# A change to a kernel

A Trainium2 kernel in raw Bass. Each change is traced through the code before it is run; then its result is given, and at the end why.

## The inputs

From the reference program:

~~~python
D_MODEL = 2048
BATCH = 1
SEQ = 256
DEPTH = 1
PLE_DIM = 256
MIX_WIDTH = D_MODEL
LRU_WIDTH = MIX_WIDTH // 2
LRU_BLOCKS = 16
LRU_BLOCK_DIM = LRU_WIDTH // LRU_BLOCKS
CONV_WIDTH = 4
LRU_C = 8.0
HEAD_DIM = 64
N_HEADS = (MIX_WIDTH - LRU_WIDTH) // HEAD_DIM
N_KV = 4
HEADS_PER_KV = N_HEADS // N_KV
KV_W = N_KV * HEAD_DIM
CMP_LEN = 32
CMP_STRIDE = 16
CMP_HIDDEN = 256
SEL_BLOCK = 64
N_SELECT = 16
N_LOCAL_FORCED = 2
WINDOW = 512
Q_BLOCK = 128
SEL_Q_CHUNK = 32
N_BUCKETS = 32
MAX_DISTANCE = 128
D_FF = 4 * D_MODEL
NORM_EPS = 1e-6
NEG_INF = -1e30
FORCE_SCORE = 1e4
IN_SIZES = (LRU_WIDTH, LRU_WIDTH, N_HEADS * HEAD_DIM, KV_W, KV_W, KV_W, KV_W, KV_W, KV_W, 3 * N_HEADS)
IN_DIM = sum(IN_SIZES)
SPLIT_POINTS = tuple(int(v) for v in np.cumsum(IN_SIZES)[:-1])
D_MIX = D_MODEL
MLSTM_WIDTH = D_MIX // 2
MLSTM_HEADS = 4
MLSTM_HEAD_DIM = MLSTM_WIDTH // MLSTM_HEADS
MLSTM_CHUNK = 128
S5_WIDTH = D_MIX - MLSTM_WIDTH
S5_GROUP = 16
S5_GROUPS = S5_WIDTH // S5_GROUP
def setup_inputs(seed=0):
    out = dict(first_inputs(seed))
    for name, value in second_inputs(seed + 1).items():
        if name != "x":
            out[name + "_2"] = value
    return out
def setup_inputs(seed=0):
    import zlib
    import numpy as np
    out = dict(_drawn_inputs(seed))
    spreads = {}
    factors = {'lru_ba': 8.0,
     'lru_bx': 7.535,
     'cmp_pe_k': 4.124,
     's5_lambda_re_2': 64.0,
     's5_lambda_im_2': 29.616,
     's5_log_dt_2': 35.8,
     's5_b_re_2': 39.456,
     's5_b_im_2': 40.736,
     's5_c_re_2': 39.72,
     's5_c_im_2': 37.76}
    for name, (base, spread) in spreads.items():
        noise = np.random.default_rng([zlib.crc32(name.encode()), seed]).standard_normal(out[name].shape)
        drawn = base * np.exp(spread * noise) if base else spread * noise
        out[name] = __import__('jax').numpy.asarray(drawn.astype(out[name].dtype))
    for name, factor in factors.items():
        out[name] = (out[name] * factor).astype(out[name].dtype)
    return out
~~~

## The kernel

This version passes the check below. Parts that the changes do not touch are left out, as marked.

~~~python
from collections import namedtuple
from contextlib import ExitStack
import math
import numpy as np
import concourse.bass as bass
from concourse import mybir
F32 = mybir.dt.float32
F32R = mybir.dt.float32r
BF16 = mybir.dt.bfloat16
U32 = mybir.dt.uint32
ALU = mybir.AluOpType
ACT = mybir.ActivationFunctionType
AX = mybir.AxisListType
P = 128
SEQ = 256
TT = SEQ // P
D = 2048
KT = D // P
# ... lines 19 to 27 left out
D_FF = 4 * D
# ... lines 29 to 38 left out
SLOTS = 4
# ... lines 40 to 57 left out
for _name, _n in (("ident", P), ("ones", P), ("tri", P), ("causal", P), ("iota", P), ("time", SEQ), ("any", TT)):
    CONST[_name] = (sum(n for _, n in CONST.values()), _n)
NCONST = sum(n for _, n in CONST.values())
Group = namedtuple("Group", "parts banks before of units half")
# ... lines 62 to 64 left out
    def up(self, signal=None):
        s = self.steps if signal is None else signal
        self.raised[s.name] = self.raised.get(s.name, 0) + 1
        self.now = s, self.raised[s.name]
        return s, 1
def build(nc, A, out):
    with ExitStack() as ctx:
# ... lines 72 to 77 left out
        raw = sb("raw", P, SLOTS, HALF)
# ... lines 79 to 88 left out
        sq_total = work[:, 1024:1536]
        rstd_lru = work[:, 1280:1536]
        rstd_tok = work[:, 444:446]
        psum = ctx.enter_context(nc.psum_tensor("psum", [P, 8, 512], F32))
# ... lines 93 to 107 left out
        ident, ones = con("ident"), con("ones")
# ... lines 109 to 120 left out
        def two(v):
            return v.rearrange("p (a t) -> p a t", a=2)
        slot_in = [sem(f"slot{i}_in") for i in range(SLOTS)]
        hi_made, lo_made = sem("hi_made"), sem("lo_made")
        unit_done = sem("unit_done")
        gemm_act, gemm_dve, half_out = sem("gemm_out_act"), sem("gemm_out_dve"), sem("half_out")
        sq_made, sq_added, sq_summed = sem("sq_made"), sem("sq_added"), sem("sq_summed")
# ... lines 128 to 168 left out
        units, turn, groups = [], [], []
# ... lines 170 to 172 left out
        def plan(src, width=HALF, split=True):
            units.append((src, width, split))
            turn.append(turns[0] if split else None)
            turns[0] += split
            return len(units) - 1
        def group(parts, by, ring=THREE):
# ... lines 179 to 182 left out
            for b in banks:
                if b in bank_group and bank_group[b] not in before:
                    before.append(bank_group[b])
# ... lines 186 to 189 left out
            g = Group(parts=parts, banks=banks, before=[past.of for past in before], of=(by, evictions[by]),
                      units=[n for part in parts for n, _ in part], half=half)
            for b in banks:
                bank_group[b] = g
            groups.append(g)
            return g
        def whole(g):
            return psum[:, g.banks[0], :]
# ... lines 198 to 202 left out
        def evicted_by(of):
            by, count = of
            return (gemm_act if by == "act" else gemm_dve), count
        def plan_pair(srcs, by, ring=THREE, halves=None, whole_units=()):
            parts = []
            for blocks in srcs:
                part = []
                for c in halves or range(2 * len(blocks)):
                    part.append((plan(blocks[c // 2][:, (c % 2) * HALF:(c % 2 + 1) * HALF], split=c not in whole_units), 8 * c))
                parts.append(part)
# ... lines 213 to 218 left out
        g_u = pairs_of(A["w_in"], 0, 8, "dve")
# ... lines 220 to 230 left out
        for c in range(MLP_CHUNKS):
            g_w1.append(pairs_of(A["mlp_w1"], CHUNK * c, CHUNK, "dve", ring=MLP_BANKS))
            g_w2.append([plan_pair([[A["mlp_w2"][4 * (i + j) + 2 * c + k] for k in range(2)] for j in range(2)], "dve",
# ... lines 234 to 240 left out
        for p in range(8):
            g_qk2 += pairs_of(A["w_in2"], 2 * p, 2, "act", whole_units=WHOLE)
            if p < 4:
                g_v2.append(plan_tokens(A["w_v2"][p], "act", WHOLE_TOKENS))
# ... lines 245 to 254 left out
        lo_ready = {n: (lo_made, turn[n] + 1) for n, u in enumerate(units) if u[2]}
        split_units = [n for n, u in enumerate(units) if u[2]]
        def raw_free(n):
            return lo_ready[n] if units[n][2] else (unit_done, n + 1)
        def halves_of(n):
            k, width = turn[n] % SPLITS, units[n][1]
# ... lines 261 to 265 left out
        SUMS_AT = (1, 10, 19, 20, 21, 22)
# ... lines 267 to 271 left out
        peer_first = g_wq[0].units[0]
        at_v = g_peer_v[0][0].units[0] - peer_first
        at_hidden = [at_v - 48 if c == 0 else at_v + 32 * (c - 1) for c in range(V_CHUNKS)]
        def end_of(g):
            return unit_done, g.units[-1] + 1
# ... lines 277 to 289 left out
        u_pad = cut(mix1, attn, 8, SEQ + 3)
# ... lines 291 to 402 left out
        best = tail(256, 256).rearrange("p (t h k) -> p t h k", t=TT, h=PH)
        place = tail(512, 256).bitcast(U32)
        place4 = place.rearrange("p (t h k) -> p t h k", t=TT, h=PH)
        part_u = tail(768, 256).bitcast(U32)
        part = [tail(1024 + 256 * s, 256).rearrange("p (t n) -> p t n", t=TT) for s in range(2)]
        peak = tail(1536, 16)
        lists = tail(1600, 768).rearrange("p (w t n) -> p w t n", w=3, t=TT)
        hot = tail(2400, 1024)
        bf = tail(256, 256).rearrange("p (a k) -> p a k", k=TOPK)
        iota, iota16 = con("iota"), con("iota")[:, 0:TOPK]
        picked = work[:, 0:2 * SEQ].rearrange("p (w t) -> p w t", w=2)
        gate_f = work[:, 1024:1280]
        def tensor_program(t):
            summed = [0]
            def mm(o, l, r, start, stop):
                return t.matmul(o, l, r, start=start, stop=stop)
            def tr(o, i):
                n = i.shape[0]
                return t.transpose(o, i, ident[0:n, 0:n])
            def sums(n, first=True, final=True):
                for i in range(n):
                    s = summed[0]
                    summed[0] += 1
                    t.wait_ge(sq_made, s + 1)
                    mm(psum[:, 7, 0:SEQ], ones, sq[:, s % 2, 0:SEQ], first and i == 0, False)
# ... lines 428 to 437 stand in the diff
                for j, part_ in enumerate(g.parts):
                    o = psum[:, g.banks[j], :]
                    k_first, k_end = part_[0][1], part_[-1][1] + 8
                    for n, k0 in part_:
                        for between in besides:
                            next(between, None)
                        t.wait_ge(*lo_ready[n])
                        hi, lo = (w.rearrange("p (k f) -> p k f", k=8) for w in halves_of(n))
                        for k in range(k0, k0 + 8):
                            if x_at is not None and j == 0 and k % 2 == 0:
                                t.wait_ge(al_made, x_at + k // 2 + 1)
                            mm(o, hi[:, k - k0, :], flat(x[:, k]), k == k_first, False)
                            made = mm(o[:, 0:SEQ], lo[:, k - k0, :], x[:, k, 0, :], False, k == k_end - 1)
                            if k == k0 + 7:
                                made.then_inc(unit_done, 1)
                            if squares and j == 0 and k % 2:
                                sums(1, k == 1, k == KT - 1)
            def zip_steps(*besides):
                while True:
                    for between in besides:
                        next(between, None)
                    yield
            def gemm(g, x, x_at=None, between=None):
                for j, part_ in enumerate(g.parts):
                    o = psum[:, g.banks[0], j * SEQ:(j + 1) * SEQ]
                    k_first, k_last = part_[0][1], part_[-1][1] + 7
                    for at, (n, k0) in enumerate(part_):
                        if between is not None:
                            next(between, None)
                        if n == g.units[0]:
                            for past in g.before:
                                t.wait_ge(*evicted_by(past))
                        if units[n][2]:
                            t.wait_ge(*lo_ready[n])
                            hi, lo = (w.rearrange("p (k f) -> p k f", k=8) for w in halves_of(n))
                        else:
                            t.wait_ge(slot_in[n % SLOTS], 16 * (n // SLOTS + 1))
                            w = raw[:, n % SLOTS, :].rearrange("p (k f) -> p k f", k=8)
                        for k in range(k0, k0 + 8):
                            if x_at is not None and j == 0 and k % 2 == 0:
                                t.wait_ge(al_made, x_at + 4 * at + (k - k0) // 2 + 1)
                            if not units[n][2]:
# ... lines 480 to 485 left out
            def gemm_tokens(pair_, x, between=None):
# ... lines 487 to 489 left out
                for n, k0 in pair_[0].parts[0]:
                    if between is not None:
                        next(between, None)
                    if units[n][2]:
                        t.wait_ge(*lo_ready[n])
                        hi, lo = (w.rearrange("p (k f) -> p k f", k=4) for w in halves_of(n))
                    else:
                        t.wait_ge(slot_in[n % SLOTS], 16 * (n // SLOTS + 1))
                        w = raw[:, n % SLOTS, :].rearrange("p (k f) -> p k f", k=4)
                    for tile, g in enumerate(pair_):
                        o = psum[:, g.banks[0], 0:SEQ]
                        tok = slice(tile * P, (tile + 1) * P)
                        for k in range(k0, k0 + 4):
                            if not units[n][2]:
                                made = mm(o, x_whole[:, k, tok], w[:, k - k0, :], k == 0, k == KT - 1)
                                continue
                            mm(o, x[:, k, 0, tok], hi[:, k - k0, :], k == 0, False)
                            mm(o, x[:, k, 0, tok], lo[:, k - k0, :], False, False)
                            made = mm(o, x[:, k, 1, tok], hi[:, k - k0, :], False, k == KT - 1)
                    made.then_inc(unit_done, 1)
            def gemm_small(n, width, bank, count):
                t.wait_ge(*lo_ready[n])
                hi, lo = (w.rearrange("p (k f) -> p k f", k=KT) for w in halves_of(n))
                o = psum[0:width, bank, 0:SEQ]
                for k in range(KT):
                    mm(o, hi[:, k, :], x2[:, k, 0, :], k == 0, False)
                    mm(o, hi[:, k, :], x2[:, k, 1, :], False, False)
                    made = mm(o, lo[:, k, :], x2[:, k, 0, :], False, k == KT - 1)
                made.then_inc(unit_done, 1)
                t.wait_ge(small_copied, count)
                for tile in range(TT):
                    made = tr(psum[:, bank, SEQ + tile * width:SEQ + (tile + 1) * width],
                              small_in_turn[0:width, tile * P:(tile + 1) * P])
# ... lines 523 to 529 stand in the diff
            t.wait_ge(table_made, 1)
            mm(psum[0:NH, 3, 0:384], tab, hot_rel, True, True).then_inc(bias_mm, 1)
            for i in range(TT * NCMP):
                made = mm(psum[:, 4, i * NH:(i + 1) * NH], hot_cmp[:, i, :], tab, True, True)
            made.then_inc(bias_mm, 1)
            def lru(hf):
                yield
                yield
                for i in range(4):
                    f = 4 * hf + i
                    b = 3 + f % 2
                    t.wait_ge(lru_conv, f + 1)
                    if f == 0:
                        t.wait_ge(small_in, 16 * 7)
                    if f >= 2:
                        t.wait_ge(lru_sig, f - 1)
                    else:
                        t.wait_ge(bias_copied, 2)
                    mm(psum[:, b, 0:SEQ], lru_w[:, 0, f, :], xc[:, i, :], True, True)
                    mm(psum[:, b, SEQ:], lru_w[:, 1, f, :], xc[:, i, :], True, True).then_inc(lru_mm, 1)
                    yield
                for _ in range(LRU_STEPS - 6):
                    yield
            def both(make):
                for hf in range(2):
                    yield from make(hf)
            beside = both(lru)
            t.wait_ge(*evicted(g_u[0]))
# ... lines 558 to 568 left out
            def lru_sums():
# ... lines 570 to 572 left out
                for i in range(4):
                    yield
                    sums(1, i == 0, i == 3)
# ... lines 576 to 583 left out
            for w, blk in enumerate(blocks):
                b = 6 - w
                for f in range(2):
                    for c in range(2):
                        n = n_cmp[w][f][c]
                        t.wait_ge(slot_in[n % SLOTS], 16 * (n // SLOTS + 1))
                        wk = raw[:, n % SLOTS, :].rearrange("p (k f) -> p k f", k=8)
# ... lines 591 to 690 left out
            for i, g in enumerate(g_out1):
                gemm(g, x2, AT_NSA if i == 0 else None)
                if i == 0:
                    t.wait_ge(attn_y, NH)
                    sums(4)
# ... lines 696 to 704 left out
            for c, n in enumerate(n_proj):
# ... lines 706 to 708 left out
                t.wait_ge(slot_in[n % SLOTS], 16 * (n // SLOTS + 1))
                w = raw[:, n % SLOTS, :].rearrange("p (f k j) -> p f k j", f=4, k=2)
# ... lines 711 to 783 left out
            def mlstm():
# ... lines 785 to 788 left out
                mm(psum[:, 7, 8:16], ones, log_f, True, True).then_inc(decay_mm, 1)
# ... lines 790 to 792 left out
                for tile in range(TT):
                    mm(psum[:, 3 + tile, :], ones, flat(diag[:, MH * tile:MH * tile + MH, :]), True, True).then_inc(spread_mm, 1)
# ... lines 795 to 827 left out
                for hd in range(MH):
                    vs = slice(hd * MD, (hd + 1) * MD)
                    for j in range(2):
# ... lines 831 to 835 left out
                        mm(psum[:, b, MD:MD + 1], kd, ones[:, 0:1], True, True).then_inc(c0_mm, 1)
                    for tile in range(TT):
# ... lines 838 to 841 left out
                        mm(psum[:, b, MD:MD + 1], turned2[:, i, :], ones[:, 0:1], True, True).then_inc(within_mm, 1)
# ... lines 843 to 924 left out
        def vector_program(v):
# ... lines 926 to 928 left out
            def ahead(n):
                while split_to[0] <= min(n + SPLITS - 1, len(units) - 1):
                    m = split_to[0]
                    split_to[0] += 1
                    if units[m][2]:
                        hi, lo = halves_of(m)
                        v.wait_ge(hi_made, turn[m] + 1)
                        v.tensor_tensor(lo, raw[:, m % SLOTS, 0:units[m][1]], hi.bitcast(F32),
                                        ALU.subtract).then_inc(*up(lo_made))
            def pass_units(g, *besides):
                for n in g.units:
                    ahead(n)
                    for between in besides:
                        next(between, None)
            def root(sums_made, width, r=rstd[:, :]):
                squares[0] += sums_made
                roots[0] += 1
                v.wait_ge(sq_summed, squares[0])
                v.wait_ge(*mine.now)
                v.tensor_scalar(r, psum[:, 7, 0:SEQ], 1.0 / width, EPS, ALU.mult, ALU.add).then_inc(*up(mean_made))
                v.wait_ge(root_made, roots[0])
                v.reciprocal(r, r).then_inc(*up())
            def low_part(src, dst, i):
# ... lines 952 to 954 left out
                v.tensor_tensor(dst[:, i:i + 2, 1, :], two(src), dst[:, i:i + 2, 0, :].bitcast(F32),
# ... lines 956 to 964 left out
            def times_rstd(o, x, r=rstd[:, :]):
                v.wait_ge(*mine.now)
                return v.tensor_tensor(o, x, per_token(r), ALU.mult)
# ... lines 968 to 979 left out
            def add_normed(delta):
                for i in range(0, KT, 2):
                    d, hh = delta(i), flat(h[:, i:i + 2, :])
                    times_rstd(d, d).then_inc(*up())
# ... lines 984 to 1014 left out
            def add_halves(o, g):
                v.wait_ge(half_out, g.half + 1)
                v.wait_ge(*mine.now)
                v.tensor_tensor(o, products(g, 0), two(half[:, g.half % 2, :]), ALU.add).then_inc(*up(gemm_dve))
            def result_pair(o, g, first=False):
                if first:
                    add_halves(o, g)
                else:
                    v.wait_ge(half_out, g.half + 1)
                    v.wait_ge(*mine.now)
                    v.tensor_tensor(o, o, products(g, 0), ALU.add).then_inc(*up())
                    v.wait_ge(*mine.now)
                    v.tensor_tensor(o, o, two(half[:, g.half % 2, :]), ALU.add).then_inc(*up(gemm_dve))
                yield
            def small_copy(n, width, bank, factors=None):
                ahead(n)
                v.wait_ge(unit_done, n + 1)
                o, src = small_in_turn[0:width, :], psum[0:width, bank, 0:SEQ]
                if factors is None:
                    made = v.tensor_copy(o, src)
                else:
                    made = v.tensor_tensor(o, src, factors[0:width, :], ALU.mult)
                made.then_inc(*up(small_copied))
            v.memset(sq[:, 0, 0:1], 0.0)
            v.memset(tab[NBUCKET:NBUCKET + 1], NEG).then_inc(*up(table_made))
            for i in range(0, KT, 2):
                low_gained(h[:, i:i + 2, :], x2, i, "norm_mix_pre", i)
                if i == 0:
# ... lines 1043 to 1054 stand in the diff
            v.tensor_copy(bias_cmp.rearrange("p a b c -> p (a b c)"),
                          psum[:, 4, 0:TT * NCMP * NH]).then_inc(*up(bias_copied))
            softplus_neg(spl[0], col("lru_lambda", 0, 8), *spl[1:], 1)
            v.tensor_scalar(spl[0], spl[0], 8.0, None, ALU.mult).then_inc(*up())
            v.wait_ge(*mine.now)
            v.tensor_scalar(spl[1], spl[0], -1.0, None, ALU.mult).then_inc(*up(lru_rates))
            def lru(hf):
                def convolve(i):
                    f = 4 * hf + i
                    if f == 0:
                        v.wait_ge(pads_made, 1)
                    v.wait_ge(*mine.now)
                    v.tensor_scalar(xc[:, i, :], u_pad[:, f, 0:SEQ], col("conv_w", f), col("conv_b", f),
                                    ALU.mult, ALU.add).then_inc(*up())
                    for k in range(1, 4):
                        v.wait_ge(*mine.now)
                        v.scalar_tensor_tensor(out=xc[:, i, :], in0=u_pad[:, f, k:k + SEQ], scalar=col("conv_w", 8 * k + f),
                                               in1=xc[:, i, :], op0=ALU.mult, op1=ALU.add).then_inc(
                                                   *up(lru_conv if k == 3 else None))
                for i in range(4):
                    convolve(i)
                    yield
                for _ in range(5):
                    yield
                th_, rg_, gt = flat(th), flat(rg), flat(gate_in[:, 4 * hf:4 * hf + 4, :])
# ... lines 1080 to 1098 left out
            for i, g in enumerate(g_gate_in):
                pass_units(g, *([beside] if i >= 2 else []))
                v.wait_ge(*end_of(g))
                times_rstd(gate_in[:, 2 * i:2 * i + 2, :], two(whole(g))).then_inc(*up(gemm_dve))
# ... lines 1103 to 1105 left out
            for i, g in enumerate(g_kv):
                pass_units(g, beside)
                v.wait_ge(*end_of(g))
                if i >= 2:
                    v.wait_ge(*evicted(g_kv[i - 2]))
                times_rstd(two(xs[:, i % 2, :]), two(whole(g))).then_inc(*up(xs_made))
# ... lines 1112 to 1115 left out
            def windows():
                v.wait_ge(small_in, 16 * 7)
                for w, src in enumerate((k_cmp, v_cmp)):
                    v.wait_ge(*evicted(g_kv[w]))
                    v.wait_ge(*mine.now)
                    for m in range(2):
                        for par in range(2):
                            for g in range(NKV):
                                s = src[:, g, :].rearrange("p (a kk two) -> p kk two a", kk=8, two=2)
                                s = s[:, :, par, m:m + NCMP]
                                o = blocks[w][64 * par:64 * par + 64, 8 * m:8 * m + 8, g * NCMP:(g + 1) * NCMP]
                                e = pe_cmp[:, w, :].rearrange("p (m kk two) -> p m kk two", m=2, two=2)[:, m, :, par]
# ... lines 1128 to 1130 left out
                root(4, MW, rstd_lru)
                yield
            beside = windows()
            for i, g in enumerate(g_q):
                pass_units(g, beside)
                v.wait_ge(*end_of(g))
                v.scalar_tensor_tensor(out=q[:, 2 * i:2 * i + 2, :], in0=two(whole(g)), scalar=HEAD ** -0.5,
                                       in1=per_token(rstd[:, :]), op0=ALU.mult, op1=ALU.mult).then_inc(*up(gemm_dve))
# ... lines 1139 to 1273 left out
            for i, g in enumerate(g_out1):
                o, x = flat(projected_pair(2 * i)), xs[:, i % 2, :]
                pass_units(g)
                if i == 0:
                    root(4, MW)
                v.wait_ge(*end_of(g))
                times_rstd(two(x), two(whole(g))).then_inc(*up())
                v.wait_ge(*evicted(g_out0[i]))
                v.wait_ge(*mine.now)
                v.tensor_tensor(o, o, x, ALU.add).then_inc(*up(gemm_dve))
            root(1, D)
# ... lines 1285 to 1290 left out
            def hidden_pair(i, g):
                p = pairs_out[0]
                x = xs[:, p % 2, :]
                add_halves(two(x), g)
                times_rstd(two(x), two(x)).then_inc(*up())
# ... lines 1296 to 1372 left out
            for c in range(MLP_CHUNKS):
                for i, g in enumerate(g_w1[c]):
                    pass_units(g, rest, tables)
                    if c == 0 and i == 0:
                        root(8, D)
# ... lines 1378 to 1385 left out
            root(1, D)
# ... lines 1387 to 1399 left out
            root(1, D)
            for i in range(0, KT + 2, 2):
                if i < KT:
                    x = x_whole[:, i:i + 2, :]
                    times_rstd(x, x).then_inc(*up(xs_made))
                if i:
                    low_part(flat(x_whole[:, i - 2:i, :]), x2, i - 2)
            def s5():
                yield
                for p in range(PAIRS + 2):
# ... lines 1410 to 1420 left out
                    if now:
# ... lines 1422 to 1424 left out
                        v.tensor_tensor(two(t1), two(cs), br, ALU.mult).then_inc(*up(s5_begun))
                        v.tensor_tensor(two(t2), two(sn), bi, ALU.mult).then_inc(*up())
# ... lines 1427 to 1430 left out
                    if now:
                        product(two(t1), two(cs), bi).then_inc(*up())
                        v.tensor_tensor(two(t2), two(sn), br, ALU.mult).then_inc(*up(s5_bu_taken))
# ... lines 1434 to 1579 left out
            def onto_h(i, g):
                hh = flat(h[:, 2 * i:2 * i + 2, :])
                v.wait_ge(*end_of(g))
                v.tensor_tensor(hh, hh, whole(g), ALU.add).then_inc(*up(gemm_dve))
# ... lines 1584 to 1735 left out
            def query_pair(i, g):
                v.wait_ge(*end_of(g))
                times_rstd(q2[:, 2 * i:2 * i + 2, :], two(whole(g))).then_inc(*up(gemm_dve))
                yield
            def expert_pair(i, g):
                if i >= U_SLOTS:
                    v.wait_ge(gelu_stored[i % U_SLOTS], 16 * (i // U_SLOTS))
                o = two(gelu_slot[:, i % U_SLOTS, :])
                v.wait_ge(half_out, g.half + 1)
                v.wait_ge(*mine.now)
                v.tensor_tensor(o, products(g, 0), two(half[:, g.half % 2, :]), ALU.add).then_inc(*up())
                times_rstd(o, o).then_inc(*up(gemm_dve))
# ... lines 1748 to 1750 left out
            for i, g in enumerate(g_wq):
                pass_units(g, rest, background)
                if i == 0:
                    root(1, D)
# ... lines 1755 to 1764 left out
            root(1, D)
            for i in range(0, KT, 2):
                made = times_rstd(h[:, i:i + 2, :], h[:, i:i + 2, :])
                if i % 4 == 2:
                    made.then_inc(*up(dve_end))
        def scalar_program(a):
            mine = Order(act_steps)
            up = mine.up
            split_to, squared, summed, pairs_out, roots, scaled = [0], [0], [0], [0], [0], [0]
            taken, of_norm = [], [0] * len(SUMS_AT)
            def ahead(n):
                while split_to[0] <= min(n + SPLITS - 1, len(units) - 1):
                    m = split_to[0]
                    split_to[0] += 1
                    if units[m][2]:
                        a.wait_ge(slot_in[m % SLOTS], 16 * (m // SLOTS + 1))
                        if turn[m] >= SPLITS:
                            a.wait_ge(unit_done, split_units[turn[m] - SPLITS] + 1)
                        a.activation(halves_of(m)[0], raw[:, m % SLOTS, 0:units[m][1]], ACT.Copy).then_inc(*up(hi_made))
            def pass_units(g, *besides):
                for n in g.units:
                    ahead(n)
                    for between in besides:
                        next(between, None)
            def square(src, norm=None):
                s = squared[0]
                squared[0] += 1
                if s >= 2:
                    a.wait_ge(*taken[s - 2])
                if norm is None:
# ... lines 1795 to 1801 stand in the diff
            def root(r=rstd[:, :]):
                roots[0] += 1
                a.wait_ge(mean_made, roots[0])
                a.activation(r, r, ACT.Sqrt).then_inc(*up(root_made))
            def high_part(src, dst, i):
                pairs_out[0] += 1
                a.activation(dst[:, i:i + 2, 0, :], two(src), ACT.Copy).then_inc(*up(ah_made))
            def high_gained(src, dst, i, gain, gain_at):
                pairs_out[0] += 1
                for j in range(2):
                    made = a.activation(dst[:, i + j, 0, :], src[:, j, :], ACT.Copy, scale=col(gain, gain_at + j))
                made.then_inc(*up(ah_made))
            def gained(dst, src, gain, i):
                a.wait_ge(*mine.now)
                for j in range(2):
                    made = a.activation(dst[:, j, :], src[:, j, :], ACT.Copy, scale=col(gain, i + j))
                made.then_inc(*up())
            def high_parts(dst, n, at=0, keep=None):
                for i in range(0, n, 2):
                    p = pairs_out[0]
                    scaled[0] += 1
                    a.wait_ge(xs_made, scaled[0])
                    high_part(xs[:, p % 2, :] if keep is None else flat(keep[:, i:i + 2, :]), dst, at + i)
            def evict(g, o, func=ACT.Copy):
                a.wait_ge(*end_of(g))
                a.activation(o, whole(g), func).then_inc(*up(gemm_act))
            def take_half(g):
                a.wait_ge(*end_of(g))
                if g.half >= 2:
                    a.wait_ge(*half_taken[g.half - 2])
                a.activation(two(half[:, g.half % 2, :]), products(g, 1), ACT.Copy).then_inc(*up(half_out))
            def evict_beside(g, o):
                evict(g, o)
                yield
            a.dma_start(cols[:, :], A["cols"]).then_inc(x_in[0], 16)
            for i in range(4):
                a.dma_start(flat(h[:, 4 * i:4 * i + 4, :]), A["x"][:, 4 * i * SEQ:(4 * i + 4) * SEQ]).then_inc(x_in[i], 16)
            a.dma_start(const[:, :], A["consts"]).then_inc(params_in, 16)
            a.wait_ge(table_made, 1)
            a.activation(sq[:, 1, 0:1], sq[:, 0, 0:1], ACT.Square).then_inc(*up())
            for i in range(0, KT, 2):
                if i % 4 == 0:
                    a.wait_ge(x_in[i // 4], 16 if i else 32)
                high_gained(h[:, i:i + 2, :], x2, i, "norm_mix_pre", i)
                if i == 0:
                    ahead(1 - SPLITS)
                if i == 6:
                    ahead(2 - SPLITS)
            def squares():
                a.wait_ge(*mine.now)
                for i in range(0, KT, 4):
                    square(flat(h[:, i:i + 2, :]), 0)
                    square(flat(h[:, i + 2:i + 4, :]), 0)
                    yield
            for i, g in enumerate(g_u):
                if i == 0:
                    pass_units(g, squares())
                    root()
                else:
                    pass_units(g)
            a.wait_ge(minus_abs, 1)
            a.activation(spl[2], spl[2], ACT.Exp).then_inc(*up(minus_abs_exp))
            def lru(hf):
                yield
                yield
                for i in range(4):
                    f = 4 * hf + i
                    b = 3 + f % 2
                    a.wait_ge(lru_mm, f + 1)
                    a.activation(rg[:, i, :], psum[:, b, 0:SEQ], ACT.Sigmoid, bias=col("lru_ba", f))
                    a.activation(ig[:, i, :], psum[:, b, SEQ:], ACT.Sigmoid, bias=col("lru_bx", f)).then_inc(*up(lru_sig))
                    yield
                a.wait_ge(lru_rates, 1)
                a.wait_ge(rel_stored, 16)
                a.wait_ge(*mine.now)
                for i in range(4):
                    s = slice(4 * hf + i, 4 * hf + i + 1)
                    a.activation(th[:, i, :], rg[:, i, :], ACT.Tanh, scale=spl[0][:, s])
                yield
                for i in range(4):
                    s = slice(4 * hf + i, 4 * hf + i + 1)
                    made = a.activation(dec[:, i, :], rg[:, i, :], ACT.Exp, scale=spl[1][:, s])
                made.then_inc(*up())
                yield
                a.wait_ge(*mine.now)
                a.activation(flat(rg), flat(dec), ACT.Square).then_inc(*up(lru_decay))
                yield
                yield
# ... lines 1890 to 1900 left out
            def to_groups(dst, src):
                src = two(src)
                d = dst.rearrange("p (a two) t -> p a two t", two=2)
# ... lines 1904 to 1910 left out
            def to_tokens(dst, pair_, between):
                pass_units(pair_[0], between)
                a.wait_ge(*end_of(pair_[0]))
                for tile, g in enumerate(pair_):
                    a.activation(dst[:, tile, :], whole(g)[:, 0:SEQ], ACT.Copy,
# ... lines 1916 to 1926 left out
            def lru_squares():
# ... lines 1928 to 1933 left out
                root(rstd_lru)
# ... lines 1935 to 2015 left out
            for i, g in enumerate(g_out1):
                pass_units(g)
                if i == 0:
                    root()
# ... lines 2020 to 2023 left out
            root()
# ... lines 2025 to 2035 left out
            def result_pair(o, g, norm=None, gain=None, i=0):
                take_half(g)
                yield
                if norm is not None:
                    a.wait_ge(*evicted(g))
                    square(flat(o), norm)
# ... lines 2042 to 2079 left out
            for c in range(MLP_CHUNKS):
                for i, g in enumerate(g_w1[c]):
                    pass_units(g, rest, tables)
                    if c == 0 and i == 0:
                        root()
# ... lines 2085 to 2093 left out
            def project(c):
                if c < 4:
                    ahead(n_proj[c])
                    a.wait_ge(unit_done, n_proj[c] + 1)
                    for j in range(2):
                        at = 4 * c + 2 * j
                        a.activation(flat(emb[:, at:at + 2, :]), whole(g_emb[2 * c + j]), ACT.Copy).then_inc(*up(gemm_act))
            project(0)
            root()
# ... lines 2103 to 2141 left out
            root()
# ... lines 2143 to 2149 left out
            for p in range(8):
                g, = g_qk2[p:p + 1]
                pass_units(g)
                a.wait_ge(*end_of(g))
# ... lines 2154 to 2157 left out
                a.activation(qk_pad[:, 2 * p % 4:2 * p % 4 + 2, 3:], two(whole(g)), ACT.Copy).then_inc(*up(gemm_act))
                conv(2 * p)
                conv(2 * p + 1)
                if p < 4:
                    pass_units(g_v2[p][0])
                    a.wait_ge(*end_of(g_v2[p][0]))
                    for tile, g in enumerate(g_v2[p]):
                        a.activation(v2[:, tile, 2 * p * P:(2 * p + 2) * P], whole(g)[:, 0:SEQ],
# ... lines 2166 to 2246 left out
            def beside_units():
# ... lines 2248 to 2269 left out
                for c in range(V_CHUNKS):
                    for j in range(8):
                        yield
                        if j == 0:
                            a.wait_ge(unit_done, (g_peer_v[c - 2] if c >= 2 else g_peer_u)[-1].units[-1] + 1 if c else 1)
# ... lines 2275 to 2288 left out
            def expert_pair(i, g):
                take_half(g)
                yield
                x = gelu_slot[:, i % U_SLOTS, :]
                a.wait_ge(*evicted(g))
                a.activation(x, x, ACT.Gelu).then_inc(*up(gelu_made))
                yield
            background = beside_units()
            rest = iter(())
            for i, g in enumerate(g_wq):
                pass_units(g, rest, background)
                if i == 0:
                    root()
                rest = query_pair(i)
            for i, g in enumerate(g_peer_u):
                pass_units(g, rest, background)
                rest = expert_pair(i, g)
            for c in range(V_CHUNKS):
                for i, g in enumerate(g_peer_v[c]):
                    pass_units(g, rest, background)
                    o = h[:, 2 * i:2 * i + 2, :]
                    rest = result_pair(o, g, 5, "final", 2 * i) if c == V_CHUNKS - 1 else result_pair(o, g)
            for _ in rest:
                pass
            root()
# ... lines 2314 to 2320 stand in the diff
                    if i == 1:
                        if norm:
                            e.wait_ge(sq_summed, SUMS_AT[norm - 1])
                        e.tensor_tensor(sq_total, sq[:, (a - 1) % 2, :], sq[:, a % 2, :], ALU.add).then_inc(*up(sq_added))
                    else:
                        e.wait_ge(*mine.now)
                        e.tensor_tensor(sq_total, sq_total, sq[:, a % 2, :], ALU.add).then_inc(*up(sq_added))
            e.memset(lru_w, 0.0)
            e.memset(u_pad[:, :, 0:3], 0.0).then_inc(*up(pads_made))
            add_squares(0)
            for hf in range(2):
                ig_ = flat(ig)
                e.wait_ge(lru_sig, 4 * hf + 4)
                e.tensor_tensor(ig_, ig_, flat(xc), ALU.mult).then_inc(*up())
                e.wait_ge(lru_root, hf + 1)
                e.wait_ge(*mine.now)
                e.tensor_tensor(ig_, ig_, flat(th), ALU.mult).then_inc(*up(lru_drive))
            for g in range(NKV):
                p0, p1, pc, st = buffers(g)
                for w in range(2):
                    sm_ = st[:, 24 + 16 * w:32 + 16 * w]
                    e.wait_ge(weights_made, 2 * g + w + 1)
                    e.tensor_tensor(p1[w], p1[w], sm_[:, 4:8].unsqueeze(2).broadcast_to([P, REP, SEQ]),
                                    ALU.mult).then_inc(*up(p1_scaled))
            add_squares(1)
            add_squares(2)
            e.wait_ge(unit_done, g_w2[-1][-1].units[-1] + 1)
            for stored_ in trig_stored:
                e.wait_ge(stored_, 16 * PAIRS // 2)
            e.memset(b_w.rearrange("p a b c -> p (a b c)"), 0.0)
            e.memset(c_w.rearrange("p a b c -> p (a b c)"), 0.0)
            e.memset(glu_w.rearrange("p a b c -> p (a b c)"), 0.0).then_inc(*up(pads_made))
            wide = [P, ST, 32]
            frb, fib = fr.unsqueeze(2).broadcast_to(wide), fi.unsqueeze(2).broadcast_to(wide)
            add_squares(3, (1, 2, 3))
            e.wait_ge(params2_in, params2_total)
            e.wait_ge(coef_made, 1)
            e.tensor_tensor(c_tmp[0], c_re, frb, ALU.mult)
            e.tensor_tensor(c_tmp[1], c_im, fib, ALU.mult)
            e.tensor_tensor(c_tmp[2], c_re, fib, ALU.mult).then_inc(*up())
            add_squares(3, (4,))
            e.wait_ge(*mine.now)
            e.tensor_tensor(c_im, c_im, frb, ALU.mult).then_inc(*up())
            e.wait_ge(*mine.now)
            e.tensor_tensor(c_re, c_tmp[0], c_tmp[1], ALU.subtract)
# ... lines 2366 to 2372 stand in the diff
                sn, cs = trig[p % TRIGS]
                w1, w2 = state[p % 2]
                o = turned_re[p % 2]
                e.wait_ge(s5_scanned, 2 * p + 2)
                if p + 1 < PAIRS:
                    e.wait_ge(s5_begun, p + 2)
                if p >= 2:
                    e.wait_ge(s5_read_out, p - 1)
                e.tensor_tensor(o, cs, w1, ALU.mult).then_inc(*up())
                e.wait_ge(*mine.now)
                e.tensor_tensor(w1, sn, w1, ALU.mult)
                e.tensor_tensor(cs, cs, w2, ALU.mult).then_inc(*up())
                e.wait_ge(*mine.now)
                e.tensor_tensor(sn, sn, w2, ALU.mult)
                e.tensor_tensor(w1, w1, cs, ALU.add).then_inc(*up())
                e.wait_ge(*mine.now)
                e.tensor_tensor(o, o, sn, ALU.subtract).then_inc(*up(s5_rotated))
            add_squares(4)
            add_squares(5)
        def sync_program(s):
            stores = {g_peer_u[i + 1].units[1] + 7 if i + 1 < len(g_peer_u) else g_peer_v[0][0].units[1] + 7: i
                      for i in range(len(g_peer_u))}
            gelu_loads = {peer_first + at_hidden[c] + 4 * j + 3: (c, j) for c in range(V_CHUNKS) for j in range(8)}
            gate_loads = {peer_first + at_hidden[c] - 26 + b: (c, b) for c in range(V_CHUNKS) for b in range(16)}
            table_stores = {g_w1[0][0].units[0] + TABLES_AT + TABLE_UNITS * p + 12: p for p in range(PAIRS)}
            table_loads = {g_u2[0].units[0] + 4 * p + 4: p for p in range(PAIRS)}
# ... lines 2399 to 2410 left out
                        s.wait_ge(s5_rotated, p - TRIGS + 1)
                    s.dma_start(mix2[:, temp2 + 1024 * (p % TRIGS):temp2 + 1024 * (p % TRIGS) + 1024],
                                trig_dram[p]).then_inc(trig_loaded[p % TRIGS], 16)
            def bring_experts(n):
                if n in stores:
                    i = stores[n]
                    s.wait_ge(gelu_made, i + 1)
                    s.dma_start(gelu_dram[i], gelu_slot[:, i % U_SLOTS, :]).then_inc(gelu_stored[i % U_SLOTS], 16)
                if n in gate_loads:
                    c, b = gate_loads[n]
                    s.wait_ge(gates_stored[b % 2], 16 * 8)
                    if c >= 2 and b == 0:
                        s.wait_ge(al_made, AT_PEER + 8 * (c - 1))
                    s.dma_start(gates_in[c % 2][:, b].rearrange("p k t -> p (k t)"),
                                gate_dram[b, :, 256 * c:256 * c + 256]).then_inc(gates_loaded[c % 2], 16)
                if n in gelu_loads:
                    c, j = gelu_loads[n]
                    i = 8 * c + j
                    s.wait_ge(gelu_stored[i % U_SLOTS], 16 * (i // U_SLOTS + 1))
                    if i >= G_SLOTS:
                        s.wait_ge(al_made, AT_PEER + i - G_SLOTS + 1)
                    s.dma_start(gelu_in[:, i % G_SLOTS, :], gelu_dram[i]).then_inc(gelu_loaded[i % G_SLOTS], 16)
            for n, (src, width, _) in enumerate(units):
                if n >= SLOTS:
                    s.wait_ge(*raw_free(n - SLOTS))
# ... lines 2436 to 2442 stand in the diff
                    s.dma_start(pe_cmp, A["cmp_pe"]).then_inc(small_in, 16)
                    s.dma_start(w2_cmp, A["cmp_w2"]).then_inc(small_in, 16)
                    s.wait_ge(pads_made, 1)
                    for g in range(2):
                        s.dma_start(lru_w[g * 64:g * 64 + 64, :, :, g * 64:g * 64 + 64], A["lru_w"][g]).then_inc(small_in, 16)
                b = n - g_kv[1].units[-1]
                if 0 <= b < 16:
                    s.wait_ge(rel_stored, 16)
                    rows = bass.AP(tensor=scratch.tensor, offset=P - 1 - b, ap=[[384 - 16, 8], [8 * 384, NH], [1, SEQ]])
                    s.dma_start(bias[b::16], rows).then_inc(bias_in, 16)
                if n == 1:
                    s.wait_ge(x_in[1], 16)
                if n == 2:
                    s.wait_ge(x_in[3], 16)
                bring_tables(n)
                bring_experts(n)
                s.dma_start(raw[:, n % SLOTS, 0:width], src).then_inc(slot_in[n % SLOTS], 16)
            for i in range(4):
                s.wait_ge(dve_end, i + 1)
                s.dma_start(out[:, 4 * i * SEQ:4 * (i + 1) * SEQ], flat(h[:, 4 * i:4 * i + 4, :])).then_inc(stored, 16)
            s.wait_ge(stored, 16 * 4)
        block = ctx.enter_context(nc.Block())
        block.sync(sync_program)
        block.scalar(scalar_program)
        block.vector(vector_program)
# ... lines 2468 to 2488 left out
def _constants():
    i = np.arange(P)
    parts = {
        "ident": np.eye(P), "ones": np.ones((P, P)), "tri": i[:, None] <= i[None, :],
# ... lines 2493 to 2497 left out
def kernel(**inputs):
# ... lines 2499 to 2556 left out
    return np.ascontiguousarray(got.reshape(P, KT, SEQ).transpose(2, 1, 0)).reshape(1, SEQ, D)
~~~

## The check

Each version is built for the chip and then run in the instruction-level simulator with its race detector on. The run must end, and the outputs must be finite and agree with the reference within bounds. A version can fail by a data race, a semaphore race, a deadlock, NaN or inf, wrong values, a read of memory that it has not written, or a refusal by the build. The simulator fills memory that was never written with NaN and refuses most reads of bytes that still belong to an earlier tile.

## Change 1, to the kernel above

~~~diff
--- before.py
+++ after.py
@@ -428,10 +428,11 @@
                     mm(psum[:, 7, 0:SEQ], ones, sq[:, s % 2, SEQ:2 * SEQ], False,
                        final and i == n - 1).then_inc(sq_summed, 1)
             def sums_of_added(norm):
-                summed[0] += 8
-                t.wait_ge(sq_added, 7 * (norm + 1))
+                summed[0] += 7
+                t.wait_ge(sq_added, 6 * (norm + 1))
                 mm(psum[:, 7, 0:SEQ], ones, sq_total[:, 0:SEQ], True, False)
-                mm(psum[:, 7, 0:SEQ], ones, sq_total[:, SEQ:2 * SEQ], False, True).then_inc(sq_summed, 1)
+                mm(psum[:, 7, 0:SEQ], ones, sq_total[:, SEQ:2 * SEQ], False, False)
+                sums(1, False)
             def gemm_wide(g, x, x_at=None, besides=(), squares=False):
                 for past in g.before:
                     t.wait_ge(*evicted_by(past))
@@ -523,7 +524,7 @@
                 made.then_inc(small_turned, 1)
             for i, g in enumerate(g_u):
                 gemm(g, x2, AT_N1 if i == 0 else None)
-                if i == 0:
+                if i == 1:
                     t.wait_ge(params_in, 16)
                     sums_of_added(0)
             t.wait_ge(small_in, 16 * 7)
@@ -1043,12 +1044,17 @@
                     ahead(1 - SPLITS)
                 if i == 6:
                     ahead(2 - SPLITS)
-            for i, g in enumerate(g_u):
-                pass_units(g)
-                if i == 0:
-                    root(1, D)
-                v.wait_ge(*end_of(g))
-                times_rstd(u_pad[:, 2 * i:2 * i + 2, 3:], two(whole(g))).then_inc(*up(gemm_dve))
+            def evict_input(i):
+                v.wait_ge(*end_of(g_u[i]))
+                times_rstd(u_pad[:, 2 * i:2 * i + 2, 3:], two(whole(g_u[i]))).then_inc(*up(gemm_dve))
+            pass_units(g_u[0])
+            pass_units(g_u[1])
+            root(1, D)
+            evict_input(0)
+            evict_input(1)
+            for i in (2, 3):
+                pass_units(g_u[i])
+                evict_input(i)
             v.wait_ge(bias_mm, 1)
             v.tensor_copy(rel, psum[0:NH, 3, 0:384]).then_inc(*up(bias_copied))
             v.wait_ge(bias_mm, 2)
@@ -1795,7 +1801,8 @@
                     summed[0] += 1
                     taken.append((sq_summed, summed[0]))
                 else:
-                    taken.append((sq_added, 7 * norm + max(of_norm[norm], 1)))
+                    last = of_norm[norm] == 7
+                    taken.append((sq_summed, summed[0] + 1) if last else (sq_added, 6 * norm + max(of_norm[norm], 1)))
                     of_norm[norm] += 1
                     summed[0] += of_norm[norm] == 8
                 a.activation(sq[:, s % 2, :], src, ACT.Square).then_inc(*up(sq_made))
@@ -2314,7 +2321,7 @@
         def gpsimd_program(e):
             mine = Order(pool_steps)
             up = mine.up
-            def add_squares(norm, pairs=range(1, 8)):
+            def add_squares(norm, pairs=range(1, 7)):
                 for i in pairs:
                     a = ADDED_FROM[norm] + i
                     e.wait_ge(sq_made, a + 1)
@@ -2366,7 +2373,7 @@
             e.tensor_tensor(c_im, c_tmp[2], c_im, ALU.add).then_inc(*up())
             e.wait_ge(*mine.now)
             e.tensor_scalar(c_im, c_im, -1.0, None, ALU.mult).then_inc(*up(c_scaled))
-            add_squares(3, (5, 6, 7))
+            add_squares(3, (5, 6))
             e.wait_ge(h_added, 24)
             e.memset(qk_pad[:, :, 0:3], 0.0).then_inc(*up(pads_made))
             for p in range(PAIRS):
@@ -2436,7 +2443,7 @@
                 if n == g_u[-1].units[-1] + SLOTS + SPLITS:
                     s.wait_ge(bias_copied, 1)
                     s.dma_start(scratch, rel.unsqueeze(1).broadcast_to([NH, 8, 384])).then_inc(rel_stored, 16)
-                if n == SLOTS:
+                if n == g_u[2].units[0]:
                     s.dma_start(tab[0:NBUCKET], A["rel_bias"]).then_inc(small_in, 16)
                     s.dma_start(hot_cmp, A["hot_cmp"]).then_inc(small_in, 16)
                     s.dma_start(hot_rel, A["hot_rel"]).then_inc(small_in, 16)
~~~

### Trace

1. The hunks, in order.
 - Tensor, `sums_of_added`: `summed` rises by 7, the wait becomes `sq_added` at 6 * (norm + 1), the second `sq_total` matmul no longer stops, and `sums(1, False)` follows. Touches PSUM bank 7, `sq`, `sq_total`, `sq_made`, `sq_summed`.
 - Tensor, `g_u` loop: `params_in` wait and `sums_of_added(0)` move from after group 0 to after group 1.
 - Vector, `g_u` loop: `pass_units` of groups 0 and 1, then `root(1, D)`, then two evictions, then groups 2 and 3. Touches `u_pad`, `rstd`, `mean_made`, `gemm_dve`, `lo_made`.
 - Scalar, `square`: the eighth square of a norm records `sq_summed`; the others record `sq_added` with factor 6.
 - Gpsimd, `add_squares`: default pairs 1..6.
 - Gpsimd, norm 3: last call takes pairs (5, 6).
 - Sync: the small loads move from n == SLOTS to n == `g_u[2].units[0]`.

2. Sums on the tensor queue. Does the direct square have the right index and buffer? For norm 0, `summed[0]` goes 0 to 7, and `sums(1, False)` takes s = 7, waits `sq_made` >= 8 and reads `sq[:, 1]`. The flags: `first and i == 0` is False, the first half does not stop, and the second half has `final and i == n - 1` True and raises `sq_summed`. The group is start on `sq_total` first half, then three matmuls without start on the same columns 0:SEQ of bank 7. By the Trainium skill's PSUM page, matmuls without `first_mm` add where the bits are set, and the first one sets those columns. There is still one `sq_summed` raise per norm, so `SUMS_AT` = (1, 10, 19, 20, 21, 22) holds.

3. Adds on gpsimd. For norm 0, i = 1 reads squares 0 and 1, i = 2 reads square 2, and i = 6 reads square 6. Six raises of `sq_added`, matching 6 * (0 + 1). Norm 3 gets 3 + 1 + 2 = 6. At norm 1 the total is 12, and the wait is 12. The reuse of `sq_total` is held by `e.wait_ge(sq_summed, SUMS_AT[norm - 1])`, met only by the last matmul of the sum, after both reads of `sq_total` on the same in-order queue. No gap.

4. Could the scalar queue overwrite a square that is still to be read? Norm 0: `taken[0]` and `taken[1]` are `sq_added` 1, `taken[5]` is 5, `taken[6]` is 6, `taken[7]` is (`sq_summed`, 0 + 1). Square 7 goes to buffer 1 after add 5, which read square 5. Square 8 goes to buffer 0 after add 6, which read square 6. Square 9 goes to buffer 1 after the direct sum. Then `summed[0] += 1`. For norm 1 the values are 6 + k, as raised. This closes on the recorded counts.

5. Units of the first groups. `pairs_of(A["w_in"], 0, 8, "dve")` gives four groups; each pair has two parts of one block and each block has two halves, so group 0 has units 0..3 and group 1 units 4..7. All are split, so `turn[n]` = n here. `ahead(n)` on both the vector and scalar queues processes m up to n + SPLITS - 1. The value of SPLITS is in left-out lines; it is kept as S.

6. Vector queue, new order. `ahead(1 - SPLITS)` does m = 0 and `ahead(2 - SPLITS)` does m = 1. `pass_units(g_u[0])` ends with `ahead(3)`, so lo is made for m up to S + 2. `pass_units(g_u[1])` then calls `ahead(4)`, whose new m is S + 3, with `v.wait_ge(hi_made, turn[m] + 1)`, that is `hi_made` >= S + 4. Only after all of group 1's units does `root(1, D)` run `v.tensor_scalar(...)` with `up(mean_made)`.

7. Does the scalar queue supply that hi part? Its `g_u` loop has no hunk: at i == 0 it runs `pass_units(g, squares())` and then `root()`. The pass ends with `ahead(3)`, so m reaches S + 2 and `hi_made` is S + 3. `root()` then executes `a.wait_ge(mean_made, roots[0])` with `roots[0]` = 1. The call `ahead(4)` that would make hi for m = S + 3 stands behind this wait, in i == 1.

8. Is `mean_made` raised by anything earlier? The only printed raise is in the vector `root`, and its first call is the moved `root(1, D)`. Before it the vector queue needs `hi_made` >= S + 4, while the scalar queue stands at S + 3. The scalar queue waits for `mean_made` >= 1, the vector queue for `hi_made`. Each raise lies behind the other's wait. S cancels out, so no value of it breaks the cycle. In the earlier order `root(1, D)` followed `pass_units(g_u[0])`, needing only `hi_made` S + 3, which was available.

9. Could the tensor queue release either? It raises `unit_done` and `sq_summed`, not the two semaphores in the cycle. The moved sum also waits behind `gemm(g_u[1])`, whose unit 7 needs lo parts. Neither helps.

10. Remaining places, briefly. Loads at n = 8: `small_in` is awaited by the tensor queue only after the whole `g_u` loop, so the later issue is itself ordered by the same wait for 16 * 7. The evictions read `rstd` after `root` through `v.wait_ge(*mine.now)` in `times_rstd`. The ring named `THREE` is defined in left-out lines; it plays no part in the cycle of step 8.

11. Weighing. The accounting of squares closes in steps 2 to 4. The vector reordering forms a circular wait with the unchanged scalar `root()`, certain on every schedule and met in the first projection, before any later access matters. The forecast is a deadlock between the scalar and vector queues, with tensor, gpsimd and sync stalling after them.

Verdict before the run: it deadlocks (chance of passing: 2 in 100).

### Result

The version deadlocked.

~~~text
DeadlockException: Deadlock detected!
simulate(): machine quiescent with 46 timeline(s) still parked — deadlock:
  core 0 I-14052: parked on SemWait { wait: SyncWait { sync_type: semaphore, id: 144, ant_name: Some("lru_sig"), wait_mode: sem_ge_imm, wait_value: Some(4), wait_reg: None }, receive_overhead_ns: 35 }
  core 0 I-14537: parked on SemWait { wait: SyncWait { sync_type: semaphore, id: 105, ant_name: Some("lo_made"), wait_mode: sem_ge_imm, wait_value: Some(7), wait_reg: None }, receive_overhead_ns: 29 }
~~~

## Trying a fix

Steps 6 to 8 found this cycle. Tensor's `lo_made` 7 concerns unit 6, likely first held back with SPLITS 3; the `lru_sig` 4 wait is gpsimd's, downstream. Scalar's first `root()` must follow group 1's units, matching vector; moving vector's back would undo the change.

~~~diff
--- before.py
+++ after.py
@@ -1864,7 +1864,8 @@
                 if i == 0:
                     pass_units(g, squares())
-                    root()
                 else:
                     pass_units(g)
+                if i == 1:
+                    root()
             a.wait_ge(minus_abs, 1)
             a.activation(spl[2], spl[2], ACT.Exp).then_inc(*up(minus_abs_exp))
~~~

Scalar now makes every high part that vector needs for group 1 before waiting on `mean_made`. Tensor can finish units 0 to 7 and raise `sq_summed`, so both roots proceed, and group 0 is evicted before group 3 should need its bank. No count changes. The remaining risk is a second fault in the moved sum or in left-out users of `sq`, hidden until now; the printed accounting closes, so passing is likely. Chance of passing: 86 in 100.

The patched version passed the check.

The pass bears out the cycle, since only the place of the scalar `root()` differs, and the rest of the change passes the check with it; the patched version was not run on a chip. The patch cures the fault and gives up nothing: vector's `root(1, D)` already follows group 1's look-ahead. With `SPLITS` at 3, moving only that call back would hang on the moved sum. `SPLITS` and group 3's bank rest on left-out lines. No run tested the square accounting or the moved loads alone.

## Why change 1 failed

The deciding rule, read from the code, is that a queue does not pass its own blocked wait, so look-ahead work and a handshake between two queues need a compatible order on both. Before the change the vector `root(1, D)` followed group 0, matching the scalar order. The Trainium skill, in "Debugging Trainium Hangs", lists unsatisfiable semaphore waits as a cause of hangs, so a chip would hang too; not run there.

The trace in hindsight. The forecast of a deadlock was right, and steps 6 to 8 decided it. Step 5 takes the unit numbering from the left-out `pairs_of`, and `SPLITS` stayed unknown, though the cycle needs no value. The two printed waits are those of the tensor queue, at unit 6, and of gpsimd. The waits for `hi_made` and `mean_made` that form the cycle are read from the code, and the passing patch bears them out. The patched version keeps the changed square accounting, which supports steps 2 to 4 in the simulator; step 10's moved loads likewise pass there.

To carry over. When a step that answers another queue's semaphore is moved past look-ahead work on one queue, compare the order of that work and that handshake on both queues, counting the last look-ahead index issued before each wait.
